# A change to a kernel

A Trainium2 kernel in raw Bass. Each change is traced through the code before it is run; then its result is given, and at the end why.

## The inputs

From the reference program:

~~~python
D_MODEL = 1024
BATCH = 1
SEQ = 256
DEPTH = 1
BLOCK = 128
A_GROUPS = 4
A_GROUP_DIM = 128
A_WIDTH = A_GROUPS * A_GROUP_DIM
B_HEADS = 4
B_QK_DIM = 64
B_V_DIM = 2 * B_QK_DIM
B_QK_WIDTH = B_HEADS * 2 * B_QK_DIM
B_WIDTH = B_HEADS * B_V_DIM
C_HEADS = 8
C_HEAD_DIM = 64
C_WIDTH = C_HEADS * C_HEAD_DIM
N_BRANCHES = 3
GATE_WIDTH = N_BRANCHES * D_MODEL
IN_SPLITS = (A_WIDTH, A_WIDTH, B_QK_WIDTH, B_QK_WIDTH, B_WIDTH, C_WIDTH, C_WIDTH, C_WIDTH, GATE_WIDTH)
IN_WIDTH = 2 * A_WIDTH + 2 * B_QK_WIDTH + B_WIDTH + 3 * C_WIDTH + GATE_WIDTH
N_EXPERTS = 16
N_GROUPS = 4
EXPERTS_PER_GROUP = N_EXPERTS // N_GROUPS
TOP_K = 2
D_FF_EXPERT = 512
EPS = 1e-6
kernel_name = "hybrid_gated_gmlp_diffattn_stickbreak_groupmoe"
_drawn_inputs = setup_inputs
def setup_inputs(seed: int = 0) -> dict:
    key = jax.random.key(seed)
    ks = jax.random.split(key, 20)
    f32 = jnp.float32
    resid = (2 * DEPTH) ** -0.5
    nrm = lambda k, shape, s: jax.random.normal(k, shape, dtype=f32) * s
    return {
        "x": nrm(ks[0], (BATCH, SEQ, D_MODEL), 1.0),
        "norm_mix_gain": 1.0 + nrm(ks[1], (DEPTH, D_MODEL), 0.02),
        "w_in": nrm(ks[2], (DEPTH, D_MODEL, IN_WIDTH), D_MODEL ** -0.5),
        "gmlp_w_s": nrm(ks[3], (DEPTH, A_GROUPS, BLOCK, BLOCK), BLOCK ** -0.5),
        "gmlp_b_s": 1.0 + nrm(ks[4], (DEPTH, A_GROUPS, BLOCK), 0.02),
        "gmlp_v_gain": 1.0 + nrm(ks[5], (DEPTH, A_WIDTH), 0.02),
        "diff_lambda": nrm(ks[6], (DEPTH, 4, B_QK_DIM), 0.1),
        "diff_subln_gain": 1.0 + nrm(ks[7], (DEPTH, B_V_DIM), 0.02),
        "w_up_a": nrm(ks[8], (DEPTH, A_WIDTH, D_MODEL), A_WIDTH ** -0.5),
        "w_up_b": nrm(ks[9], (DEPTH, B_WIDTH, D_MODEL), B_WIDTH ** -0.5),
        "w_up_c": nrm(ks[10], (DEPTH, C_WIDTH, D_MODEL), C_WIDTH ** -0.5),
        "w_out": nrm(ks[11], (DEPTH, D_MODEL, D_MODEL), D_MODEL ** -0.5 * resid),
        "norm_ffn_gain": 1.0 + nrm(ks[12], (DEPTH, D_MODEL), 0.02),
        "router_w": nrm(ks[13], (D_MODEL, N_EXPERTS), D_MODEL ** -0.5),
        "router_bias": nrm(ks[14], (N_EXPERTS,), 0.01),
        "moe_w1": nrm(ks[15], (DEPTH, N_EXPERTS, D_MODEL, D_FF_EXPERT), D_MODEL ** -0.5),
        "moe_w3": nrm(ks[16], (DEPTH, N_EXPERTS, D_MODEL, D_FF_EXPERT), D_MODEL ** -0.5),
        "moe_w2": nrm(ks[17], (DEPTH, N_EXPERTS, D_FF_EXPERT, D_MODEL), D_FF_EXPERT ** -0.5 * resid),
        "final_gain": 1.0 + nrm(ks[18], (D_MODEL,), 0.02),
    }
def setup_inputs(seed=0):
    import zlib
    import numpy as np
    out = dict(_drawn_inputs(seed))
    spreads = {}
    factors = {'norm_mix_gain': 2.781,
     'gmlp_b_s': 19.294,
     'gmlp_v_gain': 27.903,
     'final_gain': 24.51,
     'diff_lambda': 5.671,
     'diff_subln_gain': 64.0,
     'norm_ffn_gain': 8.0,
     'router_bias': 4.012}
    for name, (base, spread) in spreads.items():
        noise = np.random.default_rng([zlib.crc32(name.encode()), seed]).standard_normal(out[name].shape)
        drawn = base * np.exp(spread * noise) if base else spread * noise
        out[name] = __import__('jax').numpy.asarray(drawn.astype(out[name].dtype))
    for name, factor in factors.items():
        out[name] = (out[name] * factor).astype(out[name].dtype)
    return out
~~~

## The kernel

This version passes the check below. Parts that the changes do not touch are left out, as marked.

~~~python
from contextlib import ExitStack
import concourse.bass as bass
import concourse.mybir as mybir
F32 = mybir.dt.float32
F32R = mybir.dt.float32r
I32 = mybir.dt.int32
ALU = mybir.AluOpType
ACT = mybir.ActivationFunctionType
AX = mybir.AxisListType
P = 128
EPS = 1e-6
LAMBDA_INIT = 0.8 - 0.6
MASKED = -1e30
def trunk(nc, x, norm_mix_gain, w_in, gmlp_w_s, gmlp_b_s, gmlp_v_gain, diff_lambda, diff_subln_gain,
          w_up_a, w_up_b, w_up_c, w_out, norm_ffn_gain, router_w, router_bias,
          moe_w1, moe_w3, moe_w2, final_gain, out):
    T, D = x.shape[1], x.shape[2]
    TT, KD = T // P, D // P
    NG = gmlp_w_s.shape[1]
    AW = NG * P
    BH, BQ = 4, 64
    CH, CD = 8, 64
    E = router_w.shape[1]
# ... lines 24 to 27 left out
    PAIRS = E // 2
    J = 64
# ... lines 30 to 33 left out
    RING, MIX_RING = 8, 4
    W1_SLOTS, W3_SLOTS, W2_SLOTS = ((4, 5), (1, 2)), (0, 3), (6, 7)
    CW = 512
    UA, VA, QB, KB, VB, QC, KC, VC = range(8)
    PROJ = [QB, KB, VB, QC, KC, VC, VA, UA]
# ... lines 39 to 41 left out
    chunks = [w_in_v[:, :, c * CW:(c + 1) * CW] for c in PROJ]
    gate_chunk, up_chunk = {}, {}
    for name, c0, up in BRANCHES:
        gate_chunk[name] = (len(chunks), len(chunks) + 2)
        up_chunk[name] = len(chunks) + 1
        chunks += [w_in_v[:, :, c0 * CW:(c0 + 1) * CW], up[0].rearrange("(k p) n -> p k n", p=P),
                   w_in_v[:, :, (c0 + 1) * CW:(c0 + 2) * CW]]
# ... lines 49 to 70 stand in the diff
    TIMELINE += [("c_sums", 6), ("c_sums", 7), ("c_logits", 6), ("c_logits", 7), ("a_gelu", 0), ("gate", (0, 0)),
                 ("c_values", 6), ("c_values", 7), ("gate", (0, 1)), ("gate", (0, 2)), ("a_mix", 0)]
    TIMELINE += [("gate", (0, d)) for d in range(3, KD)]
    TIMELINE += [("gate", (b, d)) for b in (1, 2) for d in range(KD)]
    with ExitStack() as ctx:
        def sb(name, shape, dt=F32):
            return ctx.enter_context(nc.sbuf_tensor(name, shape, dt))
# ... lines 78 to 84 stand in the diff
        ring = at("ring", [P, RING, 4096], 0, F32)
        shared = MIX_RING * SLOT
        w_hi = [at(f"w_hi{b}", [P, KD, HALF], shared + b * SLOT // 2) for b in range(2)]
        w_lo = [at(f"w_lo{b}", [P, KD, HALF], shared + SLOT + b * SLOT // 2) for b in range(2)]
        x_hi = at("x_hi", [P, KD, T], shared + 2 * SLOT)
        x_lo = at("x_lo", [P, KD, T], shared + 2 * SLOT + SLOT // 2)
        b_bias = at("b_bias", [P, BH, W3], shared + 3 * SLOT, F32)
        o_b = at("o_b", [P, TT, BH, P], shared + 3 * SLOT + 4 * BH * W3, F32)
        prob = at("prob", [P, 4, W3], shared + 3 * SLOT + 4 * (BH * W3 + TT * BH * P), F32)
# ... lines 94 to 100 stand in the diff
        qcT = work[:, 3072:4096].rearrange("p (h t) -> p h t", t=T)
        kcT = work[:, 4096:5120].rearrange("p (h t) -> p h t", t=T)
        vc = work[:, 5120:6144].rearrange("p (a n) -> p a n", a=TT)
# ... lines 104 to 110 stand in the diff
        ye = work[:, 2048:3072]
        heT = work[:, 3072:3584].rearrange("p (f j) -> p f j", j=2 * J)
# ... lines 113 to 119 stand in the diff
        lam_in = sb("lam_in", [P, 4, BQ])
        b_row = sb("b_row", [1, NG * P])
        rw = sb("rw", [P, KD, E])
        ffn_gain = sb("ffn_gain", [P, KD])
        rbias = sb("rbias", [P, E])
        wsT = sb("wsT", [P, NG, P])
        ident = sb("ident", [P, P])
        ones = sb("ones", [P, P])
        from_here = sb("from_here", [P, P])
        before = sb("before", [P, P])
# ... lines 130 to 136 left out
        ws = o_b[:, 0, :, :]
# ... lines 138 to 142 left out
        PAIR, ODD, NTH, UP_TO = range(4)
        plan_f = sb("plan_f", [P, 4, PASSES + 1])
        plan = sb("plan", [1, 4, PASSES + 1], I32)
        sums = sb("sums", [P, 3, 2 * PAIRS])
# ... lines 147 to 154 stand in the diff
        ws_masked = sem("ws_masked")
        bias_scaled, bias_masked = sem("bias_scaled"), sem("bias_masked")
        act_stat, dve_stat = sem("act_stat"), sem("dve_stat")
        xn_ready = sem("xn_ready")
        turned = sem("turned")
        turn_taken_a, turn_taken_d = sem("turn_taken_a"), sem("turn_taken_d")
        ws_turned, wsT_ready = sem("ws_turned"), sem("wsT_ready")
        w_hi_ready, w_lo_ready = sem("w_hi_ready"), sem("w_lo_ready")
        proj_done = sem("proj_done")
        pj_taken = [sem("pj_taken0"), sem("pj_taken1")]
        b_scored, b_max, b_exp, b_comb, b_diff, b_turned, b_turn_taken = (
            sem(n) for n in ("b_scored", "b_max", "b_exp", "b_comb", "b_diff", "b_turned", "b_turn_taken"))
        b_ov, b_ov_a, b_ov_d, b_normed, b_nturned, b_ready = (
            sem(n) for n in ("b_ov", "b_ov_a", "b_ov_d", "b_normed", "b_nturned", "b_ready"))
        c_scored, c_z, c_ln, c_sp, c_summed, c_lo, c_prob, c_ov, c_ready = (
# ... lines 170 to 177 stand in the diff
            sem(n) for n in ("routed", "aff_exp", "masked", "chosen_ready", "pos_done", "planned"))
        stored = sem("stored")
        events = [sem(n) for n in ("sel", "gated", "gathered", "xg_a", "xg_d", "w1_done", "w3_done", "silu", "he",
                                   "he_turned", "heT", "gt_turned", "gt", "y_done", "ye_a", "ye_d", "scattered")]
        (sel_ready, gated_ready, gathered, xg_a, xg_d, w1_done, w3_done, silu_ready, he_ready,
# ... lines 183 to 198 stand in the diff
        def before_experts(j):
            return len([i for i in range(NC) if i % MIX_RING == j]) if j < MIX_RING else 0
        SS, MS, RS, NRS = 0, 8, 16, 20
        LAMP, LAME, NLAM = 24, 26, 28
        NMAX, SUM, COEF = 32, 40, 48
        SSB, MSB, RSB = 56, 64, 72
# ... lines 205 to 210 stand in the diff
            dst = {UA: uT, VA: va, QB: qbT, KB: kbT, VB: vb, QC: qcT, KC: kcT, VC: vc}[PROJ[c]]
            if PROJ[c] in (VA, VB, VC):
                return dst[:, :, half * HALF:(half + 1) * HALF]
            return dst[:, 2 * half:2 * half + 2, :]
        def bank_view(c, half):
            return bank[:, PJ + half, :].rearrange("p (h t) -> p h t", t=T)
# ... lines 217 to 219 left out
            with eng.Fori(0, passes) as n:
                expert_pass(n)
        def planned_value(eng, row, n, lo, hi):
            return eng.value_load(plan[0:1, row, bass.ds(n, 1)], min_val=lo, max_val=hi)
# ... lines 224 to 230 stand in the diff
                sp.dma_start(ring[:, j, :].rearrange("p (k n) -> p k n", n=matrix.shape[3]),
                             matrix[0, idx].rearrange("(k p) n -> p k n", p=P)).then_inc(slot_full[j], 16)
            for i in range(NC):
                if i == gate_chunk["C"][1]:
                    sp.wait_ge(b_max, BH)
                    sp.wait_ge(c_ov, CH)
                    sp.wait_ge(b_nturned, 2)
                    sp.wait_ge(act_stat, 7)
# ... lines 239 to 258 stand in the diff
            def after_pair(p, odd, w1_too):
                passes = planned_value(sp, UP_TO, p, 1, PASSES)
                sp.wait_ge(w3_done, passes + 1)
                for e in range(2):
                    expert_chunk(W3_SLOTS[e], moe_w3, 2 * p + 2 + e)
                sp.wait_ge(y_done, 2 * passes + 1)
                for e in range(2):
                    expert_chunk(W2_SLOTS[e], moe_w2, 2 * p + 2 + e)
                if w1_too:
                    sp.wait_ge(w1_done, passes + 1)
                    for e in range(2):
                        expert_chunk(W1_SLOTS[odd][e], moe_w1, 2 * p + 4 + e)
            sp.wait_ge(planned, 1)
            with sp.Fori(0, PAIRS // 2 - 1) as pp:
                for odd in range(2):
                    after_pair(pp * 2 + odd, odd, True)
# ... lines 275 to 281 stand in the diff
        def _(pool):
            pool.memset(ident[:, :], 0.0).then_inc(pool_step, 1)
            pool.wait_ge(pool_step, 1)
            pool.affine_select(out=ident[:, :], in_=ident[:, :], compare_op=ALU.not_equal, fill=1.0, base=0,
# ... lines 286 to 293 left out
                               pattern=[[-1, P]], channel_multiplier=1).then_inc(consts_pool, 1)
            pool.affine_select(out=before[:, :], in_=ones[:, :], compare_op=ALU.is_gt, fill=0.0, base=0,
                               pattern=[[1, P]], channel_multiplier=-1).then_inc(consts_pool, 1)
            for c in (0, 2):
# ... lines 298 to 303 stand in the diff
                                   pattern=[[0, NG], [-1, P]], channel_multiplier=1).then_inc(ws_masked, 1)
                pool.wait_ge(bias_scaled, BH)
                pool.affine_select(out=b_bias[:, :, 0:P], in_=b_bias[:, :, 0:P], compare_op=ALU.is_ge, fill=MASKED,
                                   base=0, pattern=[[0, BH], [-1, P]], channel_multiplier=1)\
                    .then_inc(bias_masked, 1)
                pool.affine_select(out=b_bias[:, :, P:W3], in_=b_bias[:, :, P:W3], compare_op=ALU.is_ge, fill=MASKED,
# ... lines 310 to 317 stand in the diff
                pool.tensor_tensor(w_lo[q % 2][:, :, :], w_half(q), w_hi[q % 2][:, :, :].bitcast(F32),
                                   ALU.subtract).then_inc(w_lo_ready, 1)
                if q == 0:
                    masks()
                    pool.wait_ge(xn_ready, TT)
                    pool.dma_start(gain[:, :], norm_ffn_gain[0].partition_broadcast(P)).then_inc(ld_ffn, 16)
            pool.wait_ge(ld_small, 16 * 7)
            pool.tensor_tensor(rw[:, :, :], rw[:, :, :], ffn_gain[:, :].unsqueeze(2).to_broadcast([P, KD, E]),
                               ALU.mult).then_inc(rw_scaled, 1)
            pool.wait_ge(xn2_ready, TT)
            pool.dma_start(gain[:, :], final_gain.partition_broadcast(P)).then_inc(ld_final, 16)
        @block.scalar
        def _(act):
            def square_sum(src, dst, width):
                act.activation(scratch_of(width), src, ACT.Square, accum_out=dst).then_inc(act_stat, 1)
            def scratch_of(width):
                return scratch[:, 0:width]
# ... lines 335 to 356 stand in the diff
            sqrt(col(RS, TT), col(MS, TT), 2)
            for g in range(4):
                act.wait_ge(turned, g + 1)
                act.activation(x_hi[:, 2 * g:2 * g + 2, :], bank[:, SC + g, :].rearrange("p (k t) -> p k t", t=T),
                               ACT.Copy).then_inc(turn_taken_a, 1)
            act.preload_act_table_set("natural_log_exp_and_others")
            def proj(c, half):
                if half or PROJ[c] in (UA, VA):
                    return
                act.wait_ge(proj_done, 2 * c + 1)
                act.activation(proj_dst(c, half), bank_view(c, half), ACT.Copy).then_inc(pj_taken[0], 1)
            def b_scores(h):
                q = h % 2
                act.wait_ge(b_max, h + 1)
                for m in range(2):
                    for blk, (lo, hi) in enumerate(((0, P), (P, W3))):
                        act.activation(prob[:, 2 * q + m, lo:hi], prob[:, 2 * q + m, lo:hi], ACT.Exp,
                                       bias=col(NMAX + 4 * q + 2 * blk + m),
                                       accum_out=col(SUM + 4 * q + 2 * blk + m)).then_inc(b_exp, 1)
                if h == 0:
                    act.wait_ge(dve_stat, 4)
                    act.activation(col(LAME, 2), col(LAMP, 2), ACT.Exp).then_inc(act_stat, 1)
            def b_turn(h):
# ... lines 380 to 382 left out
                act.activation(diffT[:, h % 2, :], bank[:, TR, 0:W3], ACT.Copy).then_inc(b_turn_taken, 1)
            def b_values(h):
# ... lines 385 to 390 left out
            def b_norm(_):
                sqrt(col(RSB, TT * BH), col(MSB, TT * BH), 6)
            def b_done(_):
# ... lines 394 to 417 left out
            def a_gelu_(_):
                act.wait_ge(pj_taken[0], 8)
                act.wait_ge(pj_taken[1], 8)
# ... lines 421 to 424 left out
                for a in range(TT):
                    if a:
                        act.wait_ge(act_stat, 6)
                    act.activation(mix_scratch, va[:, a, :], ACT.Square,
                                   accum_out=col(SSV + a)).then_inc(act_stat, 1)
                sqrt(col(RSV, TT), col(MSV, TT), 8)
            def gate_(b, d):
                n = KD * b + d
                act.wait_ge(proj_done, 16 + n + 1)
                if n >= 2:
                    act.wait_ge(up_taken, n - 1)
                act.activation(gate[:, n % 2, :], bank[:, PJ + n % 2, 0:T], ACT.Sigmoid)\
                   .then_inc(pj_taken[n % 2], 1)
# ... lines 438 to 443 left out
            def turned_rows(half, a):
                act.wait_ge(turned2, 2 * a + 1)
                act.activation(hT[:, 0:4, a * P:(a + 1) * P], bank[:, SC + 2 * a, :].rearrange("p (k t) -> p k t", t=P),
                               ACT.Copy).then_inc(turn2_a, 1)
# ... lines 448 to 454 stand in the diff
            sqrt(col(RS, TT), col(MS, TT), 10)
            act.preload_act_table_set("natural_log_exp_and_others")
            act.wait_ge(routed, 1)
            act.wait_ge(nrs_ready, 1)
            for a in range(TT):
                act.activation(rt[:, 0, a * E:(a + 1) * E], bank[:, SC, a * E:(a + 1) * E], ACT.Exp,
                               scale=col(NRS + a)).then_inc(aff_exp, 1)
# ... lines 462 to 482 left out
            act.wait_ge(act_stat, 11)
            for a in range(TT):
                if a:
                    act.wait_ge(act_stat, 11 + a)
                act.activation(scratch_of(D).rearrange("p (b n) -> p b n", b=2), bank[:, a:4:2, :], ACT.Square,
                               accum_out=col(SS + a)).then_inc(act_stat, 1)
# ... lines 489 to 491 left out
        def _(dve):
# ... lines 493 to 497 left out
            def mean_inverse(dst, src, width):
                stat(dve.tensor_scalar(dst, src, 1.0 / width, EPS, ALU.mult, ALU.add))
                stat(dve.reciprocal(dst, dst))
# ... lines 501 to 540 stand in the diff
                    dve.wait_ge(bias_masked, 2)
                dve.wait_ge(b_scored, h + 1)
                p2 = prob[:, 2 * q:2 * q + 2, :]
                for m in range(2):
                    dve.scalar_tensor_tensor(out=prob[:, 2 * q + m, :], in0=bank[:, SC + m, 0:W3], scalar=B_SCALE,
                                             in1=b_bias[:, h, :], op0=ALU.mult, op1=ALU.add).then_inc(b_comb, 1)
# ... lines 547 to 553 left out
            def b_combine(h):
                q = h % 2
                if h == 0:
                    dve.wait_ge(ld_small, 16 * 7)
# ... lines 558 to 562 left out
                    dve.wait_ge(act_stat, 4)
                    dve.scalar_tensor_tensor(out=col(NLAM), in0=col(LAME + 1), scalar=-LAMBDA_INIT, in1=col(LAME),
                                             op0=ALU.add, op1=ALU.subtract).then_inc(consts_dve, 1)
# ... lines 566 to 586 left out
            def b_values(h):
# ... lines 588 to 590 left out
            def b_norm(_):
# ... lines 592 to 598 left out
            def b_done(_):
# ... lines 600 to 619 left out
            def a_gelu_(_):
                dve.wait_ge(act_stat, 7)
                mean_inverse(col(MSV, TT), col(SSV, TT), AW)
                dve.wait_ge(act_stat, 8)
                for a in range(TT):
                    dve.scalar_tensor_tensor(out=va[:, a, :], in0=va[:, a, :], scalar=col(RSV + a),
                                             in1=v_gain[:, :], op0=ALU.mult, op1=ALU.mult).then_inc(a_vn, 1)
# ... lines 627 to 633 left out
            def gate_(b, d):
# ... lines 635 to 637 left out
                dve.wait_ge(pj_taken[n % 2], 8 + n // 2 + 1)
                dve.wait_ge(up_done, n + 1)
                if b == 0:
                    dve.tensor_tensor(mergedT[:, d, :], gate[:, n % 2, :], bank[:, UP + n % 2, 0:T], ALU.mult)\
                       .then_inc(up_taken, 1)
                else:
                    dve.tensor_tensor(gated_up[:, n % 2, :], gate[:, n % 2, :], bank[:, UP + n % 2, 0:T], ALU.mult)\
                       .then_inc(up_taken, 1)
                    dve.wait_ge(up_taken, n + 1)
                    if b == 2:
# ... lines 648 to 653 stand in the diff
            for step, i in TIMELINE:
                if step in STEPS:
                    STEPS[step](i)
            def turned_rows(a):
# ... lines 658 to 671 stand in the diff
            dve.wait_ge(act_stat, 11)
            dve.tensor_scalar(col(NRS, TT), col(RS, TT), -1.0, None, ALU.mult).then_inc(nrs_ready, 1)
            dve.wait_ge(ld_ffn, 16)
            for a in range(TT):
                dve.scalar_tensor_tensor(out=xn[:, a, :], in0=h_sb[:, a, :], scalar=col(RS + a),
                                         in1=gain[:, :], op0=ALU.mult, op1=ALU.mult).then_inc(xn2_ready, 1)
# ... lines 678 to 688 left out
            def small(i, n):
# ... lines 690 to 774 left out
            for i, shift in enumerate((1, 2, 4)):
                src = sums[:, i, :]
                dst = sums[:, i + 1, PAIRS:] if i < 2 else plan_f[:, UP_TO, 0:PAIRS]
# ... lines 778 to 792 left out
            dve.scalar_tensor_tensor(out=odd_row, in0=odd_row, scalar=-2.0, in1=pair_row,
                                     op0=ALU.mult, op1=ALU.add).then_inc(masked, 1)
# ... lines 795 to 798 left out
            def expert_pass(n):
# ... lines 800 to 806 left out
                dve.tensor_tensor(he, silu, bank[:, 7, :], ALU.mult).then_inc(he_ready, 1)
# ... lines 808 to 813 left out
            for a in range(TT):
                dve.wait_ge(act_stat, 12 + a)
                mean_inverse(col(MS + a), col(SS + a), D)
            dve.wait_ge(ld_final, 16)
            for a in range(TT):
# ... lines 819 to 857 stand in the diff
                pe.wait_ge(w_hi_ready, q + 1)
                if c:
                    pe.wait_ge(pj_taken[half], c)
                products(bank[:, PJ + half, :], q, (0, 1), PROJ[c] in (VA, VB, VC)).then_inc(proj_done, 1)
            def b_scores(h):
# ... lines 863 to 869 stand in the diff
                    rows = slice(m * BQ, (m + 1) * BQ)
                    pe.matmul(bank[:, SC + m, 0:P], qbT[rows, h, 0:P], kbT[rows, h, 0:P], start=True, stop=True)
                    ins = pe.matmul(bank[:, SC + m, P:W3], qbT[rows, h, P:T], kbT[rows, h, :], start=True, stop=True)
# ... lines 873 to 878 stand in the diff
                    ins = pe.transpose(bank[:, TR, i * P:(i + 1) * P], diff[:, h % 2, i * P:(i + 1) * P], ident[:, :])
                ins.then_inc(b_turned, 1)
            def b_values(h):
                pe.wait_ge(b_turn_taken, h + 1)
                if h == 0:
                    pe.wait_ge(pj_taken[0], 3)
                    pe.wait_ge(pj_taken[1], 3)
# ... lines 886 to 892 left out
            def b_done(_):
                pe.wait_ge(b_normed, 1)
                pe.wait_ge(b_turn_taken, BH)
# ... lines 896 to 900 left out
            def c_scores(h):
                if h == 0:
                    pe.wait_ge(pj_taken[0], 5)
                    pe.wait_ge(pj_taken[1], 5)
                    pe.wait_ge(b_max, BH)
                if h >= 2:
                    pe.wait_ge(c_z, h - 1)
                rows, t = slice((h % 2) * CD, (h % 2 + 1) * CD), h // 2
# ... lines 909 to 921 left out
            def c_values(h):
# ... lines 923 to 929 left out
                rows, t = slice((h % 2) * CD, (h % 2 + 1) * CD), h // 2
                o = (t % 2) * T
                a, v = prob[:, h % 4, :], slice(h * CD, (h + 1) * CD)
                pe.matmul(bank[rows, OV, o:o + T], vc[:, 0, v], a[:, 0:T], start=True, stop=False,
                          skip_group_check=True)
                pe.matmul(bank[rows, OV, o + P:o + T], vc[:, 1, v], a[:, T:W3], start=False, stop=True,
                          skip_group_check=True).then_inc(c_ov, 1)
            def a_mix(_):
                pe.wait_ge(a_vn, TT)
                pe.wait_ge(c_z, CH)
                for a in range(TT):
                    for g in range(NG):
                        dst = bank[:, SC + a, g * P:(g + 1) * P]
# ... lines 943 to 945 left out
            def gate_(b, d):
# ... lines 947 to 949 left out
                pe.wait_ge(w_hi_ready, q + 1)
                pe.wait_ge(pj_taken[n % 2], 8 + n // 2)
                products(bank[:, PJ + n % 2, 0:T], q, (d % 2,), False).then_inc(proj_done, 1)
                if d == 0:
                    pe.wait_ge(*full_at(uc))
# ... lines 955 to 957 left out
                else:
                    pe.wait_ge(up_taken, n - 1)
# ... lines 960 to 963 left out
                ins.then_inc(up_done, 1)
            STEPS = {"proj": lambda i: proj(*i), "ws_turn": ws_turn, "b_scores": b_scores, "b_turn": b_turn,
                     "b_values": b_values, "b_done": b_done, "c_scores": c_scores, "c_sums": c_sums, "c_values": c_values,
                     "a_mix": a_mix, "gate": lambda i: gate_(*i)}
            for step, i in TIMELINE:
# ... lines 969 to 994 stand in the diff
                pe.wait_ge(turn2_a, a + 1)
                pe.wait_ge(turn2_d, a + 1)
                for k in range(KD):
# ... lines 998 to 1017 left out
            def two_experts(dst, lhsT, rhs, tiles):
                for k in range(tiles):
                    for e in range(2):
                        last = pe.matmul(bank[e * J:(e + 1) * J, dst, :], lhsT[:, k, e * J:(e + 1) * J],
# ... lines 1022 to 1090 left out
~~~

## The check

Each version is built for the chip and then run in the instruction-level simulator with its race detector on. The run must end, and the outputs must be finite and agree with the reference within bounds. A version can fail by a data race, a semaphore race, a deadlock, NaN or inf, wrong values, a read of memory that it has not written, or a refusal by the build. The simulator fills memory that was never written with NaN and refuses most reads of bytes that still belong to an earlier tile.

## Change 1, to the kernel above

~~~diff
--- before.py
+++ after.py
@@ -49,22 +49,23 @@
     out_chunk = len(chunks)
     chunks += [w_out_v[:, :, n * CW:(n + 1) * CW] for n in range(D // CW)]
     NC = len(chunks)
-    w_in_order = [i for i in range(out_chunk) if i not in up_chunk.values()]
+    split_order = [i for i in range(NC) if i not in up_chunk.values()]
+    NH_IN = 2 * len([i for i in split_order if i < out_chunk])
     HALF = CW // 2
-    NH = 2 * len(w_in_order)
+    NH = 2 * len(split_order)
     assert D // CW == 2 and F == CW and PAIRS % 2 == 0
-    TIMELINE = [("proj", (0, 0)), ("proj", (0, 1)), ("ws_turn", 0), ("proj", (1, 0)), ("proj", (1, 1)), ("b_scores", 0),
+    TIMELINE = [("proj", (0, 0)), ("proj", (0, 1)), ("proj", (1, 0)), ("proj", (1, 1)), ("ws_turn", 0), ("b_scores", 0),
                 ("proj", (2, 0)), ("b_combine", 0), ("proj", (2, 1))]
     for h in range(BH - 1):
         TIMELINE += [("b_turn", h), ("b_scores", h + 1), ("proj", (3 + h, 0)), ("b_values", h),
                      ("b_combine", h + 1), ("proj", (3 + h, 1))]
     TIMELINE += [("b_turn", BH - 1), ("c_scores", 0), ("c_scores", 1), ("c_keep", 0), ("c_keep", 1),
-                 ("proj", (6, 0)), ("b_values", BH - 1)]
+                 ("proj", (6, 0)), ("b_values", BH - 1), ("b_norm", 0)]
     for q in range(3):
         TIMELINE += [("c_sums", 2 * q), ("c_sums", 2 * q + 1), ("c_scores", 2 * q + 2), ("c_scores", 2 * q + 3),
                      ("c_logits", 2 * q), ("c_logits", 2 * q + 1), ("c_keep", 2 * q + 2), ("c_keep", 2 * q + 3)]
         if q == 0:
-            TIMELINE += [("b_norm", 0), ("proj", (6, 1)), ("b_done", 0)]
+            TIMELINE += [("proj", (6, 1)), ("b_done", 0)]
         else:
             TIMELINE += [("proj", (7, q - 1))]
         TIMELINE += [("c_values", 2 * q), ("c_values", 2 * q + 1)]
@@ -78,7 +79,7 @@
         def sem(name):
             return ctx.enter_context(nc.semaphore(name))
         base = (nc.sbuf_base + 31) // 32 * 32
-        ring_slab = sb("ring_slab", [P, RING * 4096])
+        ring_slab = sb("ring_slab", [P, RING * 4096 + 8192])
         SLOT = 4096 * 4
         def at(name, shape, offset, dt=F32R):
             return nc.alloc_sbuf_tensor_at(name, shape, dt, offset=base + offset)
@@ -94,7 +95,7 @@
         h_sb = sb("h_sb", [P, TT, D])
         xn = sb("xn", [P, TT, D])
         mergedT = xn[:, :, :].rearrange("p a (b t) -> p (a b) t", t=T)
-        work = sb("work", [P, 8192])
+        work = at("work", [P, 8192], RING * SLOT, F32)
         qbT = work[:, 0:1024].rearrange("p (h t) -> p h t", t=T)
         kbT = work[:, 1024:2048].rearrange("p (h t) -> p h t", t=T)
         vb = work[:, 2048:3072].rearrange("p (a n) -> p a n", a=TT)
@@ -104,7 +105,7 @@
         va = work[:, 6144:7168].rearrange("p (a n) -> p a n", a=TT)
         uT = work[:, 7168:8192].rearrange("p (g t) -> p g t", t=T)
         yT = {"A": uT, "B": qbT, "C": qcT}
-        hT = work[:, 0:2048].rearrange("p (k t) -> p k t", t=T)
+        hT = work[:, 6144:8192].rearrange("p (k t) -> p k t", t=T)
         xgT = work[:, 0:1024].rearrange("p (k j) -> p k j", j=2 * J)
         silu = work[:, 1024:1024 + F]
         he = work[:, 1536:1536 + F]
@@ -113,7 +114,9 @@
         sel = work[:, 4096:4352]
         gated = work[:, 4352:4608]
         gatedT = work[:, 4608:4864]
-        scratch = work[:, 6144:7168]
+        scratch = work[:, 3072:4096]
+        merged_hi = at("merged_hi", [P, KD, T], RING * SLOT + 4 * 1024)
+        merged_lo = at("merged_lo", [P, KD, T], RING * SLOT + 4 * 4096)
         gain = sb("gain", [P, D])
         v_gain = sb("v_gain", [P, AW])
         sub_gain = sb("sub_gain", [P, 1])
@@ -147,8 +150,9 @@
         bank = ctx.enter_context(nc.psum_tensor("bank", [P, 8, 512], F32))
         PJ, UP, SC, TR, OV = 0, 2, 4, 6, 7
         slot_full = [sem(f"slot_full{s}") for s in range(RING)]
-        ld_x, ld_gain, ld_small, ld_ws, ld_ffn, ld_final = (
-            sem(n) for n in ("ld_x", "ld_gain", "ld_small", "ld_ws", "ld_ffn", "ld_final"))
+        ld_x = [sem(f"ld_x{a}") for a in range(TT)]
+        ld_gain, ld_small, ld_ws, ld_ffn, ld_final, first_half = (
+            sem(n) for n in ("ld_gain", "ld_small", "ld_ws", "ld_ffn", "ld_final", "first_half"))
         consts_pool, consts_dve = sem("consts_pool"), sem("consts_dve")
         ident_ready, rw_scaled = sem("ident_ready"), sem("rw_scaled")
         pool_step = sem("pool_step")
@@ -170,8 +174,8 @@
             sem(n) for n in ("c_scored", "c_z", "c_ln", "c_sp", "c_summed", "c_lo", "c_prob", "c_ov", "c_ready"))
         c_abs = sem("c_abs")
         a_gelu, a_vn, a_mixed, a_ready = (sem(n) for n in ("a_gelu", "a_vn", "a_mixed", "a_ready"))
-        up_done, gate_sig, up_taken, merged = (sem(n) for n in ("up_done", "gate_sig", "up_taken", "merged"))
-        out_done, h_ready = sem("out_done"), sem("h_ready")
+        up_done, gate_sig, up_taken, merged, merged_split = (sem(n) for n in ("up_done", "gate_sig", "up_taken", "merged", "merged_split"))
+        out_done, h_ready, rows_ready = sem("out_done"), sem("h_ready"), sem("rows_ready")
         xn2_ready, turned2, turn2_a, turn2_d = (sem(n) for n in ("xn2_ready", "turned2", "turn2_a", "turn2_d"))
         nrs_ready, finished = sem("nrs_ready"), sem("finished")
         routed, aff_exp, masked, chosen_ready, pos_done, planned = (
@@ -183,16 +187,18 @@
          he_turned, heT_ready, gt_turned, gt_ready, y_done, ye_a, ye_d, scattered) = events
         def full_at(i):
             return slot_full[i % MIX_RING], 16 * (i // MIX_RING + 1)
+        def half_at(q):
+            return full_at(split_order[q // 2]) if q else (first_half, 16)
         def half_read(q):
             n = q - 2 * len(PROJ)
+            if q >= NH_IN:
+                return out_done, TT * (q - NH_IN + 1)
             return proj_done, q + 1 if n < 0 else 2 * len(PROJ) + 2 * (n + 1)
         def w_half(q):
-            return slot(w_in_order[q // 2], KD)[:, :, (q % 2) * HALF:(q % 2 + 1) * HALF]
+            return slot(split_order[q // 2], KD)[:, :, (q % 2) * HALF:(q % 2 + 1) * HALF]
         def read_at(i):
-            if i >= out_chunk:
-                return out_done, 2 * (TT - 1) + i - out_chunk + 1
-            if i in w_in_order:
-                return w_lo_ready, 2 * w_in_order.index(i) + 2
+            if i in split_order:
+                return w_lo_ready, 2 * split_order.index(i) + 2
             return up_done, KD * ((i - len(PROJ)) // 3 + 1)
         def slot(i, k):
             return ring[:, i % MIX_RING, :].rearrange("p (k n) -> p k n", k=k)
@@ -205,6 +211,8 @@
         SSV, MSV, RSV = 80, 82, 84
         def col(c, n=1):
             return st[:, c:c + n]
+        def out_view(q, a):
+            return bank[:, 2 * q + a, 0:HALF]
         mix_scratch = o_b[:, :, :, :].rearrange("p a h n -> p (a h n)")[:, 0:AW]
         sub_gain_scaled = st[:, 90:91]
         def proj_dst(c, half):
@@ -224,7 +232,8 @@
         block = ctx.enter_context(nc.Block())
         @block.sync
         def _(sp):
-            sp.dma_start(h_sb[:, :, :], x[0].rearrange("(a p) d -> p a d", p=P)).then_inc(ld_x, 16)
+            for a in range(TT):
+                sp.dma_start(h_sb[:, a, :], x[0, a * P:(a + 1) * P, :]).then_inc(ld_x[a], 16)
             for event in events:
                 sp.sem_inc(event, 1)
             def expert_chunk(j, matrix, idx):
@@ -239,20 +248,25 @@
                     expert_chunk(W2_SLOTS[1], moe_w2, 1)
                 if i >= MIX_RING:
                     sp.wait_ge(*read_at(i - MIX_RING))
-                sp.dma_start(ring[:, i % MIX_RING, :].rearrange("p (k n) -> p k n", n=chunks[i].shape[2]),
-                             chunks[i]).then_inc(slot_full[i % MIX_RING], 16)
+                dst = slot(i, chunks[i].shape[1])
+                if i == 0:
+                    sp.dma_start(dst[:, :, 0:HALF], chunks[i][:, :, 0:HALF]).then_inc(first_half, 16)
+                    sp.dma_start(dst[:, :, HALF:CW], chunks[i][:, :, HALF:CW]).then_inc(slot_full[0], 16)
+                else:
+                    sp.dma_start(dst, chunks[i]).then_inc(slot_full[i % MIX_RING], 16)
             def mixer_left(j):
                 if j < MIX_RING:
                     sp.wait_ge(*read_at(max(i for i in range(NC) if i % MIX_RING == j)))
                 else:
-                    sp.wait_ge(*half_read(NH - 1))
+                    sp.wait_ge(*half_read(NH_IN - 1 if j == W2_SLOTS[0] else NH - 1))
+            for e in range(2):
+                mixer_left(W3_SLOTS[e])
+                expert_chunk(W3_SLOTS[e], moe_w3, e)
+            mixer_left(W2_SLOTS[0])
+            expert_chunk(W2_SLOTS[0], moe_w2, 0)
             for e in range(2):
                 mixer_left(W1_SLOTS[0][e])
                 expert_chunk(W1_SLOTS[0][e], moe_w1, e)
-            for e in range(2):
-                mixer_left(W3_SLOTS[e])
-                expert_chunk(W3_SLOTS[e], moe_w3, e)
-            expert_chunk(W2_SLOTS[0], moe_w2, 0)
             for e in range(2):
                 mixer_left(W1_SLOTS[1][e])
                 expert_chunk(W1_SLOTS[1][e], moe_w1, 2 + e)
@@ -275,7 +289,7 @@
             with sp.Fori(PAIRS - 2, PAIRS - 1) as p:
                 after_pair(p, 0, False)
             for a in range(TT):
-                sp.wait_ge(h_ready, TT + a + 1)
+                sp.wait_ge(rows_ready, a + 1)
                 sp.dma_start(out[0, a * P:(a + 1) * P, :], xn[:, a, :]).then_inc(stored, 16)
             sp.wait_ge(stored, 16 * TT)
         @block.gpsimd
@@ -298,6 +312,18 @@
                 pool.affine_select(out=c_mask[:, c * P:(c + 1) * P], in_=c_mask[:, c * P:(c + 1) * P],
                                    compare_op=ALU.is_gt, fill=MASKED, base=0, pattern=[[1, P]],
                                    channel_multiplier=-1).then_inc(consts_pool, 1)
+            def rows(ap):
+                return ap.partition_broadcast(P)
+            pool.dma_start(ws, gmlp_w_s[0].rearrange("g t s -> t g s")).then_inc(ld_ws, 16)
+            small = [(lam_in[:, :, :], rows(diff_lambda[0])), (v_gain[:, :], rows(gmlp_v_gain[0])),
+                     (sub_gain[:, :], diff_subln_gain[0].rearrange("(p a) -> p a", a=1)),
+                     (b_row[:, :], gmlp_b_s[0:1].rearrange("a g t -> a (g t)")),
+                     (rw[:, :, :], router_w.rearrange("(k p) e -> p k e", p=P)),
+                     (rbias[:, :], rows(router_bias))]
+            for dst, src in small:
+                pool.dma_start(dst, src).then_inc(ld_small, 16)
+            pool.dma_start(ffn_gain[:, :], norm_ffn_gain[0].rearrange("(k p) -> p k", p=P),
+                           allow_slow_non_contiguous=True).then_inc(ld_small, 16)
             def masks():
                 pool.wait_ge(ld_ws, 16)
                 pool.affine_select(out=ws, in_=ws, compare_op=ALU.is_ge, fill=0.0, base=0,
@@ -310,8 +336,7 @@
                                    base=P, pattern=[[0, BH], [-1, 2 * P]], channel_multiplier=1)\
                     .then_inc(bias_masked, 1)
             for q in range(NH):
-                i = w_in_order[q // 2]
-                pool.wait_ge(*full_at(i))
+                pool.wait_ge(*half_at(q))
                 pool.wait_ge(w_hi_ready, q + 1)
                 if q >= 2:
                     pool.wait_ge(*half_read(q - 2))
@@ -335,22 +360,10 @@
             def sqrt(dst, src, need):
                 act.wait_ge(dve_stat, need)
                 act.activation(dst, src, ACT.Sqrt).then_inc(act_stat, 1)
-            def rows(ap):
-                return ap.partition_broadcast(P)
-            act.dma_start(gain[:, :], rows(norm_mix_gain[0])).then_inc(ld_gain, 16)
-            act.dma_start(ws, gmlp_w_s[0].rearrange("g t s -> t g s")).then_inc(ld_ws, 16)
-            small = [(lam_in[:, :, :], rows(diff_lambda[0])), (v_gain[:, :], rows(gmlp_v_gain[0])),
-                     (sub_gain[:, :], diff_subln_gain[0].rearrange("(p a) -> p a", a=1)),
-                     (b_row[:, :], gmlp_b_s[0:1].rearrange("a g t -> a (g t)")),
-                     (rw[:, :, :], router_w.rearrange("(k p) e -> p k e", p=P)),
-                     (rbias[:, :], rows(router_bias))]
-            for dst, src in small:
-                act.dma_start(dst, src).then_inc(ld_small, 16)
-            act.dma_start(ffn_gain[:, :], norm_ffn_gain[0].rearrange("(k p) -> p k", p=P),
-                          allow_slow_non_contiguous=True).then_inc(ld_small, 16)
+            act.dma_start(gain[:, :], norm_mix_gain[0].partition_broadcast(P)).then_inc(ld_gain, 16)
             act.preload_act_table_set("sqrt_and_others")
-            act.wait_ge(ld_x, 16)
-            for a in range(TT):
+            for a in range(TT):
+                act.wait_ge(ld_x[a], 16)
                 if a:
                     act.wait_ge(act_stat, a)
                 square_sum(h_sb[:, a, :], col(SS + a), D)
@@ -448,7 +461,7 @@
             act.preload_act_table_set("sqrt_and_others")
             act.wait_ge(merged, 2 * KD)
             for a in range(TT):
-                act.wait_ge(h_ready, a + 1)
+                act.wait_ge(h_ready, 7 + a)
                 act.wait_ge(act_stat, 8 + a)
                 square_sum(h_sb[:, a, :], col(SS + a), D)
                 turned_rows(0, a)
@@ -501,40 +514,38 @@
             def split(q):
                 if q >= NH:
                     return
-                dve.wait_ge(*full_at(w_in_order[q // 2]))
+                dve.wait_ge(*half_at(q))
                 if q >= 2:
                     dve.wait_ge(*half_read(q - 2))
                 dve.tensor_copy(w_hi[q % 2][:, :, :], w_half(q)).then_inc(w_hi_ready, 1)
-            dve.wait_ge(act_stat, 2)
-            mean_inverse(col(MS, TT), col(SS, TT), D)
-            dve.wait_ge(act_stat, 3)
-            dve.wait_ge(ld_gain, 16)
-            for a in range(TT):
-                dve.scalar_tensor_tensor(out=xn[:, a, :], in0=h_sb[:, a, :], scalar=col(RS + a),
-                                         in1=gain[:, :], op0=ALU.mult, op1=ALU.mult).then_inc(xn_ready, 1)
             dve.wait_ge(pool_step, 6)
             dve.tensor_copy(dist, dist_i).then_inc(consts_dve, 1)
             dve.tensor_copy(iota[:, :], iota_i[:, :]).then_inc(consts_dve, 1)
             dve.wait_ge(consts_dve, 2)
             for h in range(BH):
                 dve.tensor_scalar(b_bias[:, h, :], dist, -SLOPES[h], None, ALU.mult).then_inc(bias_scaled, 1)
+            dve.wait_ge(act_stat, 2)
+            mean_inverse(col(MS, TT), col(SS, TT), D)
+            dve.wait_ge(act_stat, 3)
+            dve.wait_ge(ld_gain, 16)
+            for a in range(TT):
+                dve.scalar_tensor_tensor(out=xn[:, a, :], in0=h_sb[:, a, :], scalar=col(RS + a),
+                                         in1=gain[:, :], op0=ALU.mult, op1=ALU.mult).then_inc(xn_ready, 1)
+            split(0)
             for g in range(4):
                 dve.wait_ge(turn_taken_a, g + 1)
                 dve.tensor_tensor(x_lo[:, 2 * g:2 * g + 2, :],
                                   bank[:, SC + g, :].rearrange("p (k t) -> p k t", t=T),
                                   x_hi[:, 2 * g:2 * g + 2, :].bitcast(F32), ALU.subtract).then_inc(turn_taken_d, 1)
-                if g == 1:
-                    split(0)
             split(1)
             def ws_turn(_):
                 dve.wait_ge(ws_turned, 1)
-                dve.tensor_copy(wsT[:, :, :], bank[:, SC, :].rearrange("p (g t) -> p g t", t=P)).then_inc(wsT_ready, 1)
+                dve.tensor_copy(wsT[:, :, :], bank[:, TR, :].rearrange("p (g t) -> p g t", t=P)).then_inc(wsT_ready, 1)
             def proj(c, half):
+                if half or PROJ[c] in (UA, VA):
+                    dve.wait_ge(proj_done, 2 * c + half + 1)
+                    dve.tensor_copy(proj_dst(c, half), bank_view(c, half)).then_inc(pj_taken[half], 1)
                 split(2 * c + half + 2)
-                if not half and PROJ[c] not in (UA, VA):
-                    return
-                dve.wait_ge(proj_done, 2 * c + half + 1)
-                dve.tensor_copy(proj_dst(c, half), bank_view(c, half)).then_inc(pj_taken[half], 1)
             def b_scores(h):
                 q = h % 2
                 if h == 0:
@@ -648,6 +659,12 @@
                         dve.wait_ge(merged, d + 1)
                     dve.tensor_tensor(mergedT[:, d, :], mergedT[:, d, :], gated_up[:, n % 2, :], ALU.add)\
                        .then_inc(merged, 1)
+                if b == 2:
+                    dve.wait_ge(merged, KD + d + 1)
+                    dve.tensor_copy(merged_hi[:, d, :], mergedT[:, d, :]).then_inc(merged_split, 1)
+                    dve.wait_ge(merged_split, 2 * d + 1)
+                    dve.tensor_tensor(merged_lo[:, d, :], mergedT[:, d, :], merged_hi[:, d, :].bitcast(F32),
+                                      ALU.subtract).then_inc(merged_split, 1)
             STEPS = {"proj": lambda i: proj(*i), "ws_turn": ws_turn, "b_scores": b_scores, "b_combine": b_combine, "b_values": b_values,
                      "b_norm": b_norm, "b_done": b_done, "c_scores": c_scores, "c_keep": c_keep,
                      "c_logits": c_logits, "a_gelu": a_gelu_, "a_mix": a_mix, "gate": lambda i: gate_(*i)}
@@ -658,14 +675,13 @@
                 dve.wait_ge(turned2, 2 * a + 2)
                 dve.tensor_copy(hT[:, 4:8, a * P:(a + 1) * P],
                                 bank[:, SC + 2 * a + 1, :].rearrange("p (k t) -> p k t", t=P)).then_inc(turn2_d, 1)
-            for a in range(TT):
-                for n in range(2):
-                    dve.wait_ge(out_done, 2 * a + n + 1)
-                    ins = dve.tensor_tensor(h_sb[:, a, n * CW:(n + 1) * CW], h_sb[:, a, n * CW:(n + 1) * CW],
-                                            bank[:, 2 * n + a, :], ALU.add)
-                    if a and n == 0:
-                        turned_rows(0)
-                ins.then_inc(h_ready, 1)
+            for q in range(4):
+                for a in range(TT):
+                    dve.wait_ge(out_done, TT * q + a + 1)
+                    dve.tensor_tensor(h_sb[:, a, q * HALF:(q + 1) * HALF], h_sb[:, a, q * HALF:(q + 1) * HALF],
+                                      out_view(q, a), ALU.add).then_inc(h_ready, 1)
+                split(NH_IN + q + 2)
+            turned_rows(0)
             dve.wait_ge(act_stat, 10)
             mean_inverse(col(MS, TT), col(SS, TT), D)
             turned_rows(1)
@@ -819,39 +835,38 @@
                 dve.wait_ge(act_stat, 14 + a)
                 dve.scalar_tensor_tensor(out=xn[:, a, :].rearrange("p (b n) -> p b n", b=2), in0=bank[:, a:4:2, :],
                                          scalar=col(RS + a), in1=gain[:, :].rearrange("p (b n) -> p b n", b=2),
-                                         op0=ALU.mult, op1=ALU.mult).then_inc(h_ready, 1)
+                                         op0=ALU.mult, op1=ALU.mult).then_inc(rows_ready, 1)
         @block.tensor
         def _(pe):
-            pe.wait_ge(xn_ready, TT)
             pe.wait_ge(ident_ready, 1)
-            for g in range(4):
-                for i in range(4):
-                    k, a = 2 * g + i // 2, i % 2
-                    ins = pe.transpose(bank[:, SC + g, i * P:(i + 1) * P], xn[:, a, k * P:(k + 1) * P], ident[:, :])
-                ins.then_inc(turned, 1)
-            pe.wait_ge(turn_taken_d, 4)
+            for a in range(TT):
+                pe.wait_ge(xn_ready, a + 1)
+                for k in range(KD):
+                    ins = pe.transpose(bank[:, SC + k // 2, (k % 2) * T + a * P:(k % 2) * T + (a + 1) * P],
+                                       xn[:, a, k * P:(k + 1) * P], ident[:, :])
+                    if a and k % 2:
+                        ins.then_inc(turned, 1)
+            pe.wait_ge(turn_taken_a, 4)
             def ws_turn(_):
                 pe.wait_ge(ws_masked, 1)
+                pe.wait_ge(turn_taken_d, 4)
                 for g in range(NG):
-                    ins = pe.transpose(bank[:, SC, g * P:(g + 1) * P], ws[:, g, :], ident[:, :])
+                    ins = pe.transpose(bank[:, TR, g * P:(g + 1) * P], ws[:, g, :], ident[:, :])
                 ins.then_inc(ws_turned, 1)
             def products(dst, q, tiles, stationary_x):
                 b = q % 2
-                first = True
-                for w, xs in ((w_hi[b], (x_hi, x_lo)), (w_lo[b], (x_hi,))):
-                    if w is w_lo[b]:
+                parts = ((w_hi[b], x_hi), (w_hi[b], x_lo), (w_lo[b], x_hi))
+                for part, (w, xp) in enumerate(parts):
+                    if q == 0 and part == 1:
+                        pe.wait_ge(turn_taken_d, 4)
+                    if part == 2:
                         pe.wait_ge(w_lo_ready, q + 1)
                     for i, m in enumerate(tiles):
                         for k in range(KD):
-                            for xp in xs:
-                                last = w is w_lo[b] and k == KD - 1
-                                if stationary_x:
-                                    ins = pe.matmul(dst[:, i * T:(i + 1) * T], xp[:, k, m * P:(m + 1) * P], w[:, k, :],
-                                                    start=first, stop=last, skip_group_check=True)
-                                else:
-                                    ins = pe.matmul(dst[:, i * T:(i + 1) * T], w[:, k, m * P:(m + 1) * P], xp[:, k, :],
-                                                    start=first, stop=last, skip_group_check=True)
-                                first = False
+                            lhsT, rhs = ((xp[:, k, m * P:(m + 1) * P], w[:, k, :]) if stationary_x else
+                                         (w[:, k, m * P:(m + 1) * P], xp[:, k, :]))
+                            ins = pe.matmul(dst[:, i * T:(i + 1) * T], lhsT, rhs, start=(part + i + k == 0),
+                                            stop=(part == 2 and k == KD - 1), skip_group_check=True)
                 return ins
             def proj(c, half):
                 q = 2 * c + half
@@ -863,7 +878,6 @@
                 if h == 0:
                     pe.wait_ge(pj_taken[0], 2)
                     pe.wait_ge(pj_taken[1], 2)
-                    pe.wait_ge(wsT_ready, 1)
                 else:
                     pe.wait_ge(b_max, h)
                 for m in range(2):
@@ -873,6 +887,8 @@
                 ins.then_inc(b_scored, 1)
             def b_turn(h):
                 pe.wait_ge(b_diff, h + 1)
+                if h == 0:
+                    pe.wait_ge(wsT_ready, 1)
                 if h >= 1:
                     pe.wait_ge(b_turn_taken, h)
                 for i in range(3):
@@ -969,26 +985,32 @@
                 if step in STEPS:
                     STEPS[step](i)
             def turn_rows(a):
-                pe.wait_ge(h_ready, a + 1)
+                pe.wait_ge(h_ready, 7 + a)
                 for b in range(2):
                     for i in range(4):
                         k = 4 * b + i
                         ins = pe.transpose(bank[:, SC + 2 * a + b, i * P:(i + 1) * P],
                                            h_sb[:, a, k * P:(k + 1) * P], ident[:, :])
                     ins.then_inc(turned2, 1)
-            pe.wait_ge(merged, 2 * KD)
-            pe.wait_ge(up_taken, 3 * KD)
+            pe.wait_ge(pj_taken[0], 8 + 3 * KD // 2)
+            pe.wait_ge(pj_taken[1], 8 + 3 * KD // 2)
             pe.wait_ge(a_ready, TT)
-            for a in range(TT):
-                for n in range(2):
-                    pe.wait_ge(*full_at(out_chunk + n))
-                    w = slot(out_chunk + n, KD)
+            for q in range(4):
+                if q == 1:
+                    pe.wait_ge(up_taken, 3 * KD)
+                w = q % 2
+                pe.wait_ge(w_hi_ready, NH_IN + q + 1)
+                pe.wait_ge(w_lo_ready, NH_IN + q + 1)
+                for a in range(TT):
+                    rows = slice(a * P, (a + 1) * P)
                     for k in range(KD):
-                        ins = pe.matmul(bank[:, 2 * n + a, :], mergedT[:, k, a * P:(a + 1) * P], w[:, k, :],
-                                        start=(k == 0), stop=(k == KD - 1))
+                        if q == 0 and a == 0:
+                            pe.wait_ge(merged_split, 2 * k + 2)
+                        for part, (mp, wp) in enumerate(((merged_hi, w_hi), (merged_lo, w_hi), (merged_hi, w_lo))):
+                            ins = pe.matmul(out_view(q, a), mp[:, k, rows], wp[w][:, k, :],
+                                            start=(k + part == 0), stop=(k == KD - 1 and part == 2))
                     ins.then_inc(out_done, 1)
-                    if a and n == 0:
-                        turn_rows(0)
+            turn_rows(0)
             turn_rows(1)
             pe.wait_ge(rw_scaled, 1)
             for a in range(TT):
~~~

### Trace

1. The hunks, in order.
 - Plan: `w_in_order` becomes `split_order` over all chunks except the up chunks. `NH_IN` is new, and `ws_turn` and `b_norm` move in TIMELINE.
 - Space: the slab grows by 8192 words, and `work` is aliased into it. `hT`, `scratch`, `merged_hi` and `merged_lo` get new places.
 - Semaphores: `ld_x` per tile, `first_half`, `merged_split`, `rows_ready`.
 - Helpers: `half_at`, `half_read`, `read_at`, `out_view`.
 - SP: split loads, and a new order of expert loads.
 - Pool: takes over the small loads. ACT: loses them, and its `h_ready` waits change.
 - DVE: prologue order, `ws_turn` from bank TR, `split` after the copies, a merged split, and out adds in quarters.
 - PE: transposes per row tile, product order, `wsT_ready` wait moved, output projection in three f32r parts.

2. Bytes. The slab was 8*4096*4 = 131072 with a separate `work` of 32768. It is now 163840, the same total. `work` starts at RING*SLOT = 131072 and ends at 163840, exactly the end of the slab. No growth.

3. Overlays in `work`, in words. `merged_hi` is 1024:3072 (kbT, vb), `merged_lo` is 4096:6144 (kcT, vc), `hT` is 6144:8192 (va, uT) and `scratch` is 3072:4096 (qcT). Could the merged split overwrite a branch input still to be read? `yT` is uT 7168:8192, qbT 0:1024 and qcT 3072:4096, none of them under the merged tiles. The readers of kbT, vb, kcT and vc are attention steps. They precede gate b=2 on PE, and DVE waits `up_done` there. Closed.

4. `scratch` over qcT: the first squares run before xn, hence before any projection is evacuated. The second squares wait `h_ready` 7, which follows out products that PE issued after all up products, and matmuls complete in order. The last squares overlap heT 3072:3584. They read the finished sums in banks 0..3, which follow the last y matmul; their opening wait is left out. `hT` is written after `turned2`, later than the uT reads. Closed as printed.

5. Chunk numbers. NC = 8+9+2 = 19; up chunks are 9, 12, 15. `split_order` = 0..8, 10, 11, 13, 14, 16, 17, 18, so NH = 32 and NH_IN = 28. Half 0 waits `first_half`. Half 1 waits `slot_full[0]` at 16, raised only by the second half's DMA. Chunk 4 then raises it to 32, matching `full_at(4)`. `before_experts` still counts one increment of 16 per chunk. Closed.

6. Who issues splits 28 and 29? The projections reach split(17), so the gates must issue 18..27. Their calling lines are left out. The old guard `if q >= NH: return` had a purpose only for calls to 28 and 29, which run now. split(28) waits `half_read(26)` = proj_done 16+2*11 = 38, and split(29) waits 40. PE reaches product 23 needing `pj_taken[1]` 19 from ACT gate 21 and, in gate 22, `up_taken` 21 from DVE gate 20. No cycle. The out loop then issues 30, 31 and two calls that return.

7. Ring loads: chunk 17 waits read_at(13) = w_lo_ready 24; chunk 18 waits read_at(14) = 26. Both come before split 28. Pool raises `w_lo_ready` after waiting `w_hi_ready`, so DVE's read of the slot is covered too.

8. Expert loads. Slots 0 and 3 wait w_lo_ready 28 and up_done 24. Slot 6 (x_hi, x_lo) waits proj_done 40, the last product that uses x. Slots 4 and 5 (w_hi, w_lo) wait `half_read(31)` = out_done 8. Slots 1 and 2 wait w_lo_ready 30 and 32. Each wait is the last reader.

9. Out loop. At q=0 PE waits `pj_taken` 8+12 = 20 on both halves and writes banks 0,1. At q=1 it waits `up_taken` 24 and writes banks 2,3. q=2 writes 4,5 after `a_ready` TT; q=3 writes 6,7, whose B and C readers precede the gates of b=1. q=2 needs `w_hi_ready` 31: split(30) follows DVE's q=0 adds and needs out_done 2. q=3 needs 32: split(31) needs out_done 4. Both exist without q=2 or q=3. Pool q=30 waits the same out_done 2. No cycle.

10. Merged split. b=1 brings `merged` to 8, and b=2 makes it 8+d+1, which the copy awaits. The subtraction awaits `merged_split` 2d+1, and PE awaits 2k+2: 2 for k=0, 8 for k=3, 16 for k=7. The subtract has one input bitcast to F32 and an F32R output, the x_lo form. Each matmul pairs two F32R operands, and `start` is true only at k=part=0. The three parts are hi*hi, lo*hi and hi*lo, so only lo*lo is dropped.

11. `h_ready` counts 1..8 over (q,a): 7 is q=3,a=0 and 8 is q=3,a=1. Can `turn_rows(0)` hit a bank DVE is reading? It writes 4,5, read at counts 5,6, while DVE may be reading bank 7. `turn_rows(1)` writes 6,7 after 8. ACT's square of tile a waits 7+a, so all four quarters are in. The output DMA now uses `rows_ready`. Closed.

12. Prologue. For a=1, k=1,3,5,7 raise `turned` once per bank 4..7, after both tiles' quarters. Column (k%2)*256+a*128 equals the old i*128. PE starts after turn_taken_a 4. x_lo is first read in part 1 behind turn_taken_d 4. split(0) precedes the x_lo subtractions on DVE and does not need PE products.

13. `ws_turn` writes TR = bank 6, used by x transpose g=2. It waits turn_taken_d 4, which also covers SC for b_scores(0). b_turn(0) waits `wsT_ready` before rewriting TR, and a_mix follows that on PE. Pool masks need ld_ws and bias_scaled, now issued by DVE before xn. The proj(0,1) product needs Pool's half 1, after `masks()`, which needs nothing from PE. No cycle. Where `dist` lies is left out.

14. Product order: the first matmul alone has start. The second tile's columns of the bank find cleared bits and overwrite, as the Trainium skill's PSUM page describes. Later parts accumulate. Closed.

15. `b_norm` moves ahead of c_sums(0) on ACT and DVE alike. It stays after b_values(3), with stat counts 6 and 5 still between LAMBDA and gelu. PE only waits on it in b_done, later. The small loads on Pool still total seven increments of 16.

16. Weighing: no printed line yields a fault. The riskiest new access is the output projection's reuse of w_hi/w_lo and of banks 4..7, closed by `half_read` at out_done and by `h_ready` 7+a. What remains is the left-out gate split call and the location of `dist`. The forecast is a pass.

Verdict before the run: it passes the check (chance of passing: 84 in 100).

### Result

The version passed the check.

## Why change 1 passed

A near version failed with a data race:

~~~text
PsumBankConflict: PSUM bank conflict (core 0): PE WRITE(bank) and the earlier DVE READ(bank) both use PSUM bank 0, partitions 0-31, and nothing orders them: the earlier instruction is DVE instruction #198 and engine PE is only synchronized with DVE instructions through #197.
Prior Instruction I-1235 : DVE TensorTensor wait:S[out_done]>=1 out=[dt.float32@h_sb_set:[[2048, 128], [1, 256]]] in=[dt.float32@h_sb_set:[[2048, 128], [1, 256]], dt.float32@bank_set:[[4096, 128], [1, 256]]] op=AluOpType.add  update:S[h_ready]++1
[cut]
~~~

From that version to this one:

~~~diff
--- before.py
+++ after.py
@@ -213,5 +213,5 @@
             return st[:, c:c + n]
         def out_view(q, a):
-            return bank[:, 2 * (q // 2) + a, (q % 2) * HALF:(q % 2 + 1) * HALF]
+            return bank[:, 2 * q + a, 0:HALF]
         mix_scratch = o_b[:, :, :, :].rearrange("p a h n -> p (a h n)")[:, 0:AW]
         sub_gain_scaled = st[:, 90:91]
@@ -997,5 +997,5 @@
             pe.wait_ge(a_ready, TT)
             for q in range(4):
-                if q == 2:
+                if q == 1:
                     pe.wait_ge(up_taken, 3 * KD)
                 w = q % 2
~~~

The fragile place is the output projection, where PE fills one quarter while DVE adds the previous one into `h_sb`. Nothing makes PE wait for `h_ready` between quarters. The line that keeps it right is `return bank[:, 2 * q + a, 0:HALF]`: quarters 0 to 3 take banks 0,1, then 2,3, then 4,5, then 6,7, so no bank is written twice in the loop. The first reuse is `turn_rows`: banks 4,5 behind `pe.wait_ge(h_ready, 7 + a)` with a = 0, after reads 5 and 6, and banks 6,7 behind count 8.

The near version used `2 * (q // 2) + a` with half-bank columns. Quarter 1 with a = 0 then wrote columns 256:512 of bank 0 while DVE, released by `out_done` >= 1, read columns 0:256. The message names that DVE read and says PE is synchronized only through DVE #197. Disjoint columns do not help: the rule, in the message and the Trainium skill's PSUM page, goes by bank and 32-partition quadrant.

The change that moves quarter 1 to the UP banks 2 and 3 also puts `if q == 1:` before `pe.wait_ge(up_taken, 3 * KD)`, behind which the last gate reads are done.

On a chip. No chip run of this version is shown, and a pass in the simulator leaves that open.

The trace in hindsight. The forecast was right. Steps 9 and 11 decided it. Step 9 gives each quarter its own bank pair and places the `up_taken` 24 wait before banks 2,3. Step 11 closes the reuse of 4..7 with `h_ready` 7 and 8. Neither says outright that separate banks are what replaces a missing `h_ready` wait between quarters, which is the near version's fault. Step 6 rested on left-out gate lines for splits 18 to 29, step 13 on the unseen place of `dist`, and step 4 on the left-out opening wait of the last squares. The run settles these for the simulator.

To carry over. When a matmul loop is cut into smaller output pieces that another engine drains in parallel, list the PSUM bank of each piece. Any bank written again in the same 32-partition quadrants needs a wait that covers the drain of its earlier piece, even at other columns, and any newly used bank needs its previous reader in those quadrants awaited.
